# A change to a kernel

A Trainium2 kernel in Tile for eight cores. Each change is traced through the code before it is run; then its result is given, and at the end why.

## The inputs

From the reference program:

~~~python
D_MODEL = 1024
BATCH = 1
SEQ = 512
DEPTH = 2
GRID_W = 64
CTX_LEN = 256
N_MIXERS = 2
N_ATTN_LAYERS = (DEPTH + 1) // 2
N_SSM_LAYERS = DEPTH // 2
HEAD_DIM = 128
N_HEADS = D_MODEL // HEAD_DIM
N_KV_HEADS = 2
KV_REP = N_HEADS // N_KV_HEADS
Q_BLOCK = 128
ROPE_THETA = 10000.0
SSM_GROUP = 16
SSM_GROUPS = D_MODEL // SSM_GROUP
SSM_STATE = 64
STEP_MIN = 1e-3
STEP_MAX = 1e-1
D_FF = 2816
CONV_W = 3
N_MOD = 6
EPS = 1e-6
kernel_name = "hybrid_attn_s5_convffn_dit"
~~~

The reference program's inputs, by name, type and shape, before any split over the cores:

~~~text
x: bfloat16 [1, 512, 1024]
c: bfloat16 [1, 1024]
ctx: bfloat16 [1, 256, 1024]
c_ctx: bfloat16 [1024]
w_mod: bfloat16 [2, 1024, 6144]
b_mod: bfloat16 [2, 6144]
g_pre_mix: bfloat16 [2, 1024]
g_post_mix: bfloat16 [2, 1024]
g_pre_ffn: bfloat16 [2, 1024]
g_post_ffn: bfloat16 [2, 1024]
w_qkv: bfloat16 [1, 1024, 1536]
q_norm_g: bfloat16 [1, 128]
k_norm_g: bfloat16 [1, 128]
w_o: bfloat16 [1, 1024, 1024]
ssm_lambda_re: bfloat16 [1, 2, 64, 64]
ssm_lambda_im: bfloat16 [1, 2, 64, 64]
ssm_log_step: bfloat16 [1, 2, 64]
ssm_b_re: bfloat16 [1, 2, 64, 64, 16]
ssm_b_im: bfloat16 [1, 2, 64, 64, 16]
ssm_c_re: bfloat16 [1, 2, 64, 16, 64]
ssm_c_im: bfloat16 [1, 2, 64, 16, 64]
ssm_d: bfloat16 [1, 1024]
w_glu_a: bfloat16 [1, 1024, 1024]
w_glu_b: bfloat16 [1, 1024, 1024]
w_up: bfloat16 [2, 1024, 5632]
conv_w: bfloat16 [2, 3, 5632]
conv_b: bfloat16 [2, 5632]
w_down: bfloat16 [2, 2816, 1024]
~~~

## The kernel

This version passes the check below. Parts that the changes do not touch are left out, as marked.

~~~python
import math
import numpy as np
import concourse.bass as bass
from concourse import mybir
F32 = mybir.dt.float32
F16 = mybir.dt.float16
BF = mybir.dt.bfloat16
I32 = mybir.dt.int32
ACT = mybir.ActivationFunctionType
ALU = mybir.AluOpType
AX = mybir.AxisListType
GROUPS = [list(range(8))]
CORES = ("core_a", "core_b", "hbm")
EPS = 1e-6
KT = 8
NCTX, NLAT = 32, 64
FW = (128, 128, 96)
CTX, LAT = 0, 1
NS = (NCTX, NLAT)
def input_shard_spec():
    return {
        "c": (None, CORES),
# ... lines 23 to 34 left out
def _consts():
# ... lines 36 to 46 left out
    col = np.tile(np.arange(64, dtype=np.float32), 8)
# ... lines 48 to 54 left out
    c32 = np.concatenate([np.tile(pf[None], (64, 1)), np.tile(pb[None], (64, 1))]).astype(np.float32)
    return np.ascontiguousarray(c16), np.ascontiguousarray(c32)
class K:
    def __init__(self, tc, ins, out):
        self.tc, self.nc, self.ins, self.out = tc, tc.nc, ins, out
        self.uid = 0
        self.ut = {}
        self.pl, self.uid_mm = None, 0
        self.L = None
    def sync(self, inst, other):
        self.tc.add_manual_dep(
            inst.ins, other.ins.name,
            mybir.DependencyInfo(mybir.DependencyClass.Sync, mybir.DependencyReason.DATA), reason="gate")
    def table(self, name):
        self.nc.scalar.preload_act_table_set(name)
    def act(self, out, in_, func, **kw):
        return self.nc.scalar.activation(out, in_, func, **kw)
    def t(self, shape, dt, name, tag=None, pool=None, **kw):
        self.uid += 1
        pool = pool or self.sb
        return pool.tile(shape, dt, name=f"{name}_{self.uid}", tag=tag or f"{name}_{self.uid}", **kw)
    def rt(self, shape, dt, tag, pool=None):
        self.uid += 1
        return (pool or self.rot_pool).tile(shape, dt, name=f"{tag}_{self.uid}", tag=tag, bufs=2)
    def e2(self, shape, dt):
        self.uid += 1
        return self.E.tile(shape, dt, name=f"e2_{self.uid}", tag="e2", bufs=4)
    def ps(self):
        self.uid += 1
        if self.pl is not None and self.uid_mm % 7 >= 3:
            p = self.pl.tile([128, 512], F32, name=f"mx_{self.uid}", tag="mx", bufs=4)
        else:
            p = self.pp.tile([128, 512], F32, name=f"mm_{self.uid}", tag="mm", bufs=3)
        self.uid_mm += 1
        return p
    def ps2(self):
        self.uid += 1
        return self.pe.tile([128, 1024], F32, name=f"pair_{self.uid}", tag="pair", bufs=2)
    def psx(self):
        self.uid += 1
        return self.pp.tile([128, 512], F32, name=f"pre_{self.uid}", tag="pre", bufs=1)
    def psk(self):
        return self.ps()
    def coll(self, out, in_, kind, pat):
        with self.tc.collective(replica_groups=GROUPS, shared_outs=[out], sems=1) as cc:
            (r,) = cc.sems
            i = cc.remote_dma_broadcast_einops(out, in_, remote_sem=r, **{kind: pat})
            cc.wait_inc(r, i, acquire=[out])
    def block(self, outs):
        return self.tc.collective(replica_groups=GROUPS, shared_outs=outs, sems=len(outs))
    def send(self, cc, i, out, in_, kind):
        pat = {"repeat": "R p f -> S p R f", "rearrange": "R p S f -> S p R f"}[kind]
        n = cc.remote_dma_broadcast_einops(out, in_, remote_sem=cc.sems[i], **{kind: pat})
        cc.wait_inc(cc.sems[i], n, acquire=[out])
    def warm(self, n):
        p = self.psx()
        for _ in range(n):
            self.nc.tensor.matmul(p[:], lhsT=self.ones[:], rhs=self.wtile[:], start=True, stop=True)
    def allgather(self, out, in_):
        self.coll(out, in_, "repeat", "R p f -> S p R f")
    def alltoall(self, out, in_):
        self.coll(out, in_, "rearrange", "R p S f -> S p R f")
    def evac(self, i, out, in_):
        if i % 2 == 0:
            return self.nc.vector.tensor_copy(out, in_)
        return self.act(out, in_, ACT.Identity)
    def run(self):
        tc, nc = self.tc, self.nc
        E = mybir.EngineType
        with tc.sbuf_pool(name="sb", bufs=1) as self.sb, tc.sbuf_pool(name="rot", bufs=2) as self.rot_pool, \
                tc.psum_pool(name="pp", bufs=1) as self.pp, \
                tc.manual_schedule(engines={E.PE, E.DVE, E.Activation, E.SP, E.Pool}):
          with tc.sbuf_pool(name="early", bufs=1) as self.E, tc.psum_pool(name="pe", bufs=1) as self.pe:
            self.setup()
            self.entry()
            self.qkv()
            V, P = nc.vector, nc.gpsimd
            next(self.bc)
            next(self.bc)
            self.turn_weights(0, 0)
            next(self.bc)
            self.weights_sum(1)
            self.products(P, (2,))
            self.wo(LAT)
            bl = self.boundary(LAT, self.pwo[LAT], self.PM[0, 0], self.G[0, 1], self.S[0, 1], 0)
            self.drain(self.bc)
            self.gather_h(CTX)
            next(bl)
            self.turn_weights(0, 1)
            next(bl)
            self.turn_weights(1, 0)
            self.conv_cols()
            self.mod_gemv(1, 0, 6, self.wm1)
            next(bl)
            self.mod_copy()
            self.warm(3)
            self.drain(bl)
            self.warm(2)
            self.gather_h(LAT)
            self.mod_gather()
            self.turn_weights(1, 1)
            self.products(P, (3,))
            self.table("silu_and_others")
          with tc.sbuf_pool(name="late", bufs=1, reuse_waits="tile") as self.L, \
                  tc.psum_pool(name="pl", bufs=1, reuse_waits="tile") as self.pl:
            self.U = self.t([64, 8, 16, 16], F16, "U", pool=self.L)
            P.memset(self.U[:].rearrange("p a b c -> p (a b c)"), 0.0)
            self.drain(self.ffn_up(0, CTX))
            up = self.ffn_up(0, LAT)
            next(up)
            self.drain(self.ffn_down(0, CTX))
            self.mod_finish()
            self.drain(up)
            self.table("natural_log_exp_and_others")
            down = self.ffn_down(0, LAT)
            next(down)
            self.kernel(0, 0)
            self.kernel(1, 0)
            self.drain(down)
            ec = self.ffn_end(0, CTX)
            next(ec)
            next(ec)
            self.weights_sum(2)
            next(ec)
            self.kernel(2, 0)
            next(ec)
            self.kernel(3)
            self.drain(ec)
            el = self.ffn_end(0, LAT)
            next(el)
            next(el)
# ... lines 186 to 203 left out
            self.warm(10)
            self.drain(self.ffn_up(1, LAT))
            self.table("natural_log_exp_and_others")
            self.drain(self.ffn_down(1, LAT))
            self.warm(5)
            self.drain(self.ffn_end(1, LAT))
    def drain(self, g):
        for _ in g:
            pass
    def load(self, out, in_, gate=None, eng=None):
        d = (eng or self.nc.sync).dma_start(out=out, in_=in_)
        if gate is not None:
            self.sync(d, gate)
        return d
    def setup(self):
        nc, ins, t = self.nc, self.ins, self.t
        self.pid = pid = nc.sync.partition_id()
        n16, n32 = _consts()
        k16, k32 = nc.inline_tensor(n16, name="k16"), nc.inline_tensor(n32, name="k32")
        self.H = H = (slice(0, 64), slice(64, 128))
        aq, gq = nc.scalar, nc.gpsimd
        self.ones = t([128, 128], BF, "ones")
        nc.vector.memset(self.ones[:], 1.0)
# ... lines 227 to 231 left out
        self.cvec = t([128, 2], BF, "cvec")
        self.load(self.cvec[:, 0:1], ins["c_ctx"].rearrange("(p f) -> p f", f=1), eng=aq)
        self.load(self.cvec[:, 1:2], ins["c"].rearrange("o (p f) -> p (o f)", f=1), eng=aq)
        wm0 = self.wm0 = t([128, 6144], BF, "wm0", tag="wm")
        self.load(wm0[:, 0:2048], ins["w_mod"][0][:, 0:2048])
        self.lst = t([128, 8], BF, "lst")
        self.lam = t([128, 2, 8], BF, "lam")
        self.c32 = t([128, n32.shape[1]], F32, "c32", pool=self.E)
        for d in range(2):
            for i, nm in enumerate(("ssm_lambda_im", "ssm_lambda_re")):
                self.load(self.lam[H[d], 1 - i, :], ins[nm][0][d].rearrange("g n -> n g"), eng=gq)
        for d in range(2):
            self.load(self.lst[H[d], :], ins["ssm_log_step"][0][d:d + 1, :].to_broadcast([64, 8]), eng=aq)
# ... lines 245 to 259 left out
        self.rope = t([128, 1024], F16, "rope", pool=self.E)
# ... lines 261 to 263 left out
    def columns_mm(self):
        nc = self.nc
        p = self.pcol = self.ps2()
        nc.tensor.matmul(p[:, 0:96], lhsT=self.vr1[:], rhs=self.ident[0:96, 0:96], start=True, stop=True)
        nc.tensor.matmul(p[:, 128:195], lhsT=self.vr2[:], rhs=self.ident[0:67, 0:67], start=True, stop=True)
    def columns_copy(self):
        nc, t, p = self.nc, self.t, self.pcol
        self.bT = t([128, 2, 6, 8], F32, "bT")
        self.act(self.bT[:].rearrange("p l m k -> p (l m k)"), p[:, 0:96], ACT.Identity)
        self.gT = t([128, 67], F32, "gT")
        self.act(self.gT[:], p[:, 128:195], ACT.Identity)
        self.gq = t([128, 2], F32, "gq")
        nc.vector.tensor_scalar(self.gq[:, 0:1], self.gT[:, 64:65], 128 ** -0.5, None, ALU.mult)
        nc.vector.tensor_copy(self.gq[:, 1:2], self.gT[:, 65:66])
        self.gd = self.gT[:, 66:67]
    def g(self, kind, l):
        o = 16 * kind + 8 * l
        return self.gT[:, o:o + 8]
    def load_qk(self, gate):
        ins, t, pid = self.ins, self.t, self.pid
        self.wqkv = t([128, KT, 3, 128], BF, "wqkv", pool=self.E)
        wq = ins["w_qkv"][0].rearrange("(k p) n -> p k n", p=128)
        kv = (pid // 4) * 128
        for i, o in ((1, kv + 1024), (0, pid * 128)):
            self.load(self.wqkv[:, :, i, :], wq[:, :, bass.ds(o, 128)], gate)
        for i in range(2):
            for d in range(2):
                self.load(self.crow[:, i, d, :], ins[("ssm_c_re", "ssm_c_im")[i]][0][d].rearrange("g c n -> (g c) n"), gate)
    def load_raw(self):
        for i in range(2):
            for d in range(2):
                self.load(self.raw[self.H[d], i], self.ins[("ssm_b_re", "ssm_b_im")[i]][0][d].rearrange("g n c -> n g c"), eng=self.nc.gpsimd)
    def bulk(self, gate):
        nc, ins, t, pid, H = self.nc, self.ins, self.t, self.pid, self.H
# ... lines 298 to 307 left out
        self.wm1 = self.t([128, 6144], BF, "wm1", tag="wm")
# ... lines 309 to 315 left out
    def load_ffn(self, l, gate):
        ins, t, pid = self.ins, self.t, self.pid
        wu = t([128, KT, 2, 352], BF, "wu", tag="wu")
        src = ins["w_up"][l].rearrange("(k p) n -> p k n", p=128)
        for h in (1, 0):
            self.load(wu[:, :, h, :], src[:, :, bass.ds(pid * 352 + 2816 * h, 352)], gate)
        wd = t([128, 3, 1024], BF, "wd", tag="wd")
        self.load(wd[:, 0:2, :], ins["w_down"][l][0:256, :].rearrange("(k p) n -> p k n", p=128), gate)
        self.load(wd[0:96, 2, :], ins["w_down"][l][256:352, :], gate)
        self.wu.append(wu)
        self.wd.append(wd)
    def conv_cols(self):
        nc = self.nc
        self.cv = self.t([128, 48], F32, "cv")
        p = self.psx()
        nc.tensor.matmul(p[:, 0:48], lhsT=self.vr3[:], rhs=self.ident[0:48, 0:48], start=True, stop=True)
        nc.vector.tensor_copy(self.cv[:], p[:, 0:48])
    def entry(self):
        nc, t, H = self.nc, self.t, self.H
        V = nc.vector
# ... lines 336 to 345 left out
        W = t([128, 3, 8], F32, "ssw", pool=self.E)
# ... lines 347 to 381 left out
        for s in range(2):
            n = NS[s]
            a = self.rt([128, KT * n], F16, "zm%d" % n)
            V.tensor_tensor(a[:].rearrange("p (k n) -> p k n", n=n), px[s][:, 0:KT * n].rearrange("p (k n) -> p k n", n=n), rbs[s][:].unsqueeze(1).to_broadcast([128, KT, n]), ALU.mult)
            xr.append(a)
            if s == 0:
                V.tensor_scalar(k, f0, 12582912.0, 12582912.0, ALU.add, ALU.subtract)
        V.tensor_sub(f0, f0, k)
        self.columns_copy()
        self.x = [t([128, KT * n], F32, "x0", tag="x%d" % s, bufs=2) for s, n in enumerate(NS)]
        self.act(mag[:], mag[:], ACT.Exp)
        self.table("silu_and_others")
        for s in range(2):
            self.act(self.x[s][:], px[s][:, 0:KT * NS[s]], ACT.Identity)
        self.mod_finish()
        G, S = self.G[0, 0], self.S[0, 0]
        self.ev = [t([128, 8, KT * n], F16, "ev", tag="ev%d" % s) for s, n in enumerate(NS)]
        with self.block([self.ev[0][:], self.ev[1][:]]) as cc:
            for s in range(2):
                n = NS[s]
                v3 = lambda a: a.rearrange("p (k n) -> p k n", n=n)
                bk = lambda a: a[:, s, :].unsqueeze(2).to_broadcast([128, KT, n])
                h = t([128, KT, n], F16, "h", tag="h%d" % s, bufs=2)
                V.tensor_tensor(v3(xr[s][:]), v3(xr[s][:]), bk(G), ALU.mult)
                V.tensor_tensor(h[:], v3(xr[s][:]), bk(S), ALU.add)
                self.send(cc, s, self.ev[s][:], h[:].rearrange("p k n -> p (k n)"), "repeat")
        inside = 2 * math.pi * (1.0 - 4e-7)
        self.act(f1, f0, ACT.Abs)
        self.act(f0, f0, ACT.Sin, scale=inside)
        self.act(f1, f1, ACT.Sin, scale=-inside, bias=self.eps[:, 2:3])
        self.table("natural_log_exp_and_others")
        self.pole_powers()
    def mod_gemv(self, l, m0, m1, wm):
        nc = self.nc
        p = self.psx()
        pv = p[:, 0:(m1 - m0) * 16].rearrange("p (c s) -> p c s", s=2)
        for c in range((m1 - m0) * 8):
            o = (m0 * 8 + c) * 128
            nc.tensor.matmul(pv[:, c, :], lhsT=wm[:, o:o + 128], rhs=self.silu[:], start=True, stop=True)
        self.pend = (l, m0, m1, pv)
    def mod_copy(self):
        l, m0, m1, pv = self.pend
        mine = self.t([128, 2, (m1 - m0) * 8], F32, "modp")
        cp = self.nc.vector.tensor_copy(mine[:], pv.rearrange("p c s -> p s c"))
        self.pend = (l, m0, m1, mine)
        return cp
    def mod_gather(self):
        l, m0, m1, mine = self.pend
        every = self.t([128, 8, 2 * (m1 - m0) * 8], F32, "mode", tag="mode")
        self.allgather(every[:], mine[:].rearrange("p s c -> p (s c)"))
        self.pend = (l, m0, m1, every)
    def mod_send(self):
        cp = self.mod_copy()
        self.mod_gather()
        return cp
    def mod_finish(self):
        nc, t = self.nc, self.t
# ... lines 439 to 445 left out
            self.pre_vec(l, 0)
        if m0 <= 4 < m1:
            self.pre_vec(l, 1)
        for i, m in ((0, 2), (1, 5)):
            if m0 <= m < m1:
                pm = self.PM[l, i] = t([128, 2, 8], F32, "PM")
                for s in range(2):
                    nc.vector.tensor_mul(pm[:, s], self.modT[:, l, s, m, :], self.g(1 + 2 * i, l))
    def pre_vec(self, l, i):
        nc = self.nc
        g = self.G[l, i] = self.t([128, 2, 8], F32, "G")
        for s in range(2):
            nc.vector.scalar_tensor_tensor(g[:, s], self.modT[:, l, s, 3 * i + 1, :], 1.0, self.g(2 * i, l), ALU.add, ALU.mult)
        self.S[l, i] = self.modT[:, l, :, 3 * i, :]
    def rsqrt(self, out, in_, scale, eps=0):
        P = in_.shape[0]
        w = in_.shape[1]
        ln = self.e2([P, w], F32) if w >= 256 else self.rt([P, w], F32, "ln%d" % w)
        self.act(ln[:], in_, ACT.Ln, scale=scale, bias=self.eps[0:P, eps:eps + 1])
        return self.act(out, ln[:], ACT.Exp, scale=-0.5)
    def qkv(self):
        nc, t = self.nc, self.t
        self.qT, self.kT = [None, None], [None, None]
        self.v = t([128, 6, 128], BF, "v", pool=self.E)
        def proj(s, which, p):
            n = NS[s]
            ev = self.ev[s][:].rearrange("p r (k n) -> p r k n", n=n)
            for k in range(KT):
                i = nc.tensor.matmul(p[:, 0:8 * n].rearrange("p (r n) -> p r n", n=n), lhsT=self.wqkv[:, k, which, :], rhs=ev[:, :, k, :], start=(k == 0), stop=(k == KT - 1))
            return i
        vt = t([128, 768], BF, "vt", pool=self.E)
        def values(s):
            p = self.ps()
            proj(s, 2, p)
            o, w = (0, 256) if s == CTX else (256, 512)
            self.act(vt[:, o:o + w], p[:, 0:w], ACT.Identity)
        def turn_values(a, b):
            if True:
                p = self.ps()
                for j in range(a, b):
                    nc.tensor.matmul(p[:, 128 * (j - a):128 * (j - a) + 128], lhsT=vt[:, 128 * j:128 * j + 128], rhs=self.ident, start=True, stop=True)
                self.evac(1 if a else 0, self.v[:, a:b, :].rearrange("p a b -> p (a b)"), p[:, 0:128 * (b - a)])
        def square(p):
            sq = self.rt([128, 512], BF, "sq", self.E)
            self.act(sq[:], p, ACT.Square)
            return sq
        def stat(sq):
            p2 = self.ps()
            nc.tensor.matmul(p2[:], lhsT=self.ones[:], rhs=sq[:], start=True, stop=True)
            rb = self.e2([128, 512], F32)
            self.rsqrt(rb[:], p2[:], 1.0 / 128)
            return rb
        def norm(p, which, rb, N):
            qn = t([128, N], F16, "qn", pool=self.E)
            nc.vector.scalar_tensor_tensor(qn[:], p, self.gq[:, which:which + 1], rb, ALU.mult, ALU.mult)
            return qn
        def rope(qn):
            p3 = self.ps()
            nc.tensor.matmul(p3[:], lhsT=self.rotm, rhs=qn[:], start=True, stop=True)
            a = self.rt([128, 512], F16, "ra", self.E)
            b = self.rt([128, 512], F16, "rbb", self.E)
            nc.vector.tensor_mul(a[:], qn[:], self.cos)
            nc.vector.tensor_mul(b[:], p3[:], self.sin)
            q = t([128, 512], F16, "qr", pool=self.E)
            nc.vector.tensor_add(q[:], a[:], b[:])
            return q
        def diag(m):
            nc.vector.reciprocal(m[:, 2:3], m[:, 1:2])
            dg = self.rt([128, 128], F16, "dgp", self.E)
            nc.vector.tensor_scalar(dg[:], self.ident, m[:, 2:3], None, ALU.mult)
            return dg
        def soften(pr, m, p):
            self.act(pr, p, ACT.Exp, bias=m[:, 0:1], accum_out=m[:, 1:2])
        send = [t([128, 8, n], BF, "os", pool=self.E) for n in NS]
        self.orecv = [t([128, 8, n], BF, "or") for n in NS]
        pc = self.ps()
        self.bulk(proj(CTX, 1, pc[:, 0:256]))
        proj(CTX, 0, pc[:, 256:512])
        sc = square(pc[:, 0:512])
        pl = [self.ps2(), self.ps2()]
        proj(LAT, 1, pl[0][:, 0:512])
        rc = stat(sc)
        sk = square(pl[0][:, 0:512])
        self.kT[CTX] = norm(pc[:, 0:256], 1, rc[:, 0:256], 256)
        self.qT[CTX] = norm(pc[:, 256:512], 0, rc[:, 256:512], 256)
        values(CTX)
        rk = stat(sk)
        self.output_matrix()
        proj(LAT, 0, pl[1][:, 0:512])
        psc = self.psx()
        mc = [self.rt([128, 3], F32, "mx", self.E) for _ in range(2)]
        cs = [slice(256 * i, 256 * i + 256) for i in range(2)]
        prc = t([128, 512], F16, "prc", pool=self.E)
        for i in range(2):
            nc.tensor.matmul(psc[:, cs[i]], lhsT=self.qT[CTX][:, 128 * i:128 * i + 128], rhs=self.kT[CTX][:], start=True, stop=True)
        turn_values(0, 2)
        sq = square(pl[1][:, 0:512])
        kn = norm(pl[0][:, 0:512], 1, rk[:], 512)
        self.kT[LAT] = rope(kn)
        for i in range(2):
            nc.vector.tensor_reduce(mc[i][:, 0:1], psc[:, cs[i]], axis=AX.X, op=ALU.max, negate=True)
        rq = stat(sq)
        for i in range(2):
            soften(prc[:, cs[i]], mc[i], psc[:, cs[i]])
        values(LAT)
        qn = norm(pl[1][:, 0:512], 0, rq[:], 512)
        self.qT[LAT] = rope(qn)
        dc = [diag(m) for m in mc]
        p = self.ps()
        for i in range(4):
            nc.tensor.matmul(p[:, 128 * i:128 * i + 128], lhsT=prc[:, 128 * i:128 * i + 128], rhs=dc[i // 2][:], start=True, stop=True)
        pTc = t([128, 4, 128], F16, "pTc", pool=self.E)
        self.act(pTc[:].rearrange("p a b -> p (a b)"), p[:], ACT.Identity)
        turn_values(2, 6)
        self.input_matrix()
        self.products(nc.gpsimd, (0, 1))
        ms, prs, pts, sp = {}, {}, {}, {}
        def scores(i):
            q = self.qT[LAT][:, 128 * i:128 * i + 128]
            p = sp[i] = self.ps2()
            nc.tensor.matmul(p[:, 256:512], lhsT=q, rhs=self.kT[CTX][:], start=True, stop=True)
            nc.tensor.matmul(p[:, 512:1024], lhsT=q, rhs=self.kT[LAT][:], start=True, stop=True)
        def peak(i):
            m = ms[i] = self.rt([128, 3], F32, "mx", self.E)
            nc.vector.tensor_reduce(m[:, 0:1], sp[i][:, 256:1024], axis=AX.X, op=ALU.max, negate=True)
        def turn(i, dg):
            pts[i] = [self.ps(), self.ps()]
            for j in range(6):
                nc.tensor.matmul(pts[i][j // 3][:, 128 * (j % 3):128 * (j % 3) + 128], lhsT=prs[i][:, 128 * j:128 * j + 128], rhs=dg[:], start=True, stop=True)
        def mix_ctx():
            p = self.psx()
            for i in range(2):
                for kt in range(2):
                    nc.tensor.matmul(p[:, 128 * i:128 * i + 128], lhsT=self.v[:, kt, :], rhs=pTc[:, 2 * i + kt, :], start=(kt == 0), stop=(kt == 1))
            self.act(send[CTX][:].rearrange("p a b -> p (a b)"), p[:, 0:256], ACT.Identity)
            self.alltoall(self.orecv[CTX][:], send[CTX][:])
        def copy_out(i, j):
            if i not in pTs:
                pTs[i] = self.rt([128, 6, 128], F16, "pT", self.E)
            self.evac(j, pTs[i][:, 3 * j:3 * j + 3, :].rearrange("p a b -> p (a b)"), pts[i][j][:, 0:384])
        def mix(i):
            p = po[i] = self.psx()
            for kt in range(6):
                nc.tensor.matmul(p[:, 0:128], lhsT=self.v[:, kt, :], rhs=pTs[i][:, kt, :], start=(kt == 0), stop=(kt == 5))
        def leave(i):
            self.act(send[LAT][:, 2 * i:2 * i + 2, :].rearrange("p a b -> p (a b)"), po[i][:, 0:128], ACT.Identity)
        pTs, po = {}, {}
        scores(0)
        scores(1)
        peak(0)
        mix_ctx()
        self.mod_gemv(0, 2, 6, self.wm0)
        for i in range(6):
            if i < 4:
                pr = prs[i] = self.rt([128, 768], F16, "pr", self.E)
                soften(pr[:], ms[i], sp[i][:, 256:1024])
            if 1 <= i < 5:
                copy_out(i - 1, 1)
            if i >= 2:
                leave(i - 2)
            if i < 3:
                peak(i + 1)
            if i < 4:
                dg = diag(ms[i])
            if 1 <= i < 5:
                copy_out(i - 1, 0)
            if i == 0:
                self.load(self.wm1[:], self.ins["w_mod"][1], self.mod_send())
            if i < 2:
                scores(i + 2)
            if i < 4:
                turn(i, dg)
            if 1 <= i < 5:
                mix(i - 1)
            if i == 3:
                self.pwo = [None, None]
                pc = self.ps()
                self.wo(CTX, pc, 0)
        self.alltoall(self.orecv[LAT][:], send[LAT][:])
        self.wo(CTX, pc, 1)
        self.mod_finish()
        self.weights_sum(0)
        self.bc = self.boundary(CTX, self.pwo[CTX], self.PM[0, 0], self.G[0, 1], self.S[0, 1], 0)
    def wo(self, s, p=None, half=None):
        nc = self.nc
        n = NS[s]
        p = p or self.ps()
        for m in range(8) if half is None else range(4 * half, 4 * half + 4):
            for k in range(KT):
                nc.tensor.matmul(p[:, m * n:(m + 1) * n], lhsT=self.wo_w[:, k, 128 * m:128 * m + 128], rhs=self.orecv[s][:, k, :], start=(k == 0), stop=(k == KT - 1))
        self.pwo[s] = p[:, 0:8 * n]
    def stat(self, sq, n, eps=0):
        nc = self.nc
        p = self.ps()
        for k in range(KT):
            nc.tensor.matmul(p[:, 0:n], lhsT=self.ones[:], rhs=sq[:, k * n:(k + 1) * n], start=(k == 0), stop=(k == KT - 1))
        rb = self.rt([128, n], BF, "rstd%d" % n)
        self.rsqrt(rb[:], p[:, 0:n], 1.0 / 1024, eps)
        return rb
    def boundary(self, s, z, PM, G, S, eps):
        nc, t = self.nc, self.t
        n = NS[s]
        v3 = lambda a: a.rearrange("p (k n) -> p k n", n=n)
        bk = lambda a: a[:, s, :].unsqueeze(2).to_broadcast([128, KT, n])
        bt = lambda a: a.unsqueeze(1).to_broadcast([128, KT, n])
        sq = self.rt([128, KT * n], BF, "bsq%d" % n)
        self.act(sq[:], z, ACT.Square)
        zm = self.rt([128, KT * n], BF, "zm%d" % n)
        nc.vector.tensor_tensor(v3(zm[:]), v3(z), bk(PM), ALU.mult)
        yield 1
        rb = self.stat(sq, n, eps)
        yield 1
        nc.vector.tensor_tensor(v3(zm[:]), v3(zm[:]), bt(rb[:]), ALU.mult)
        xn = t([128, KT * n], F32, "xn", tag="x%d" % s, bufs=2)
        nc.vector.tensor_add(xn[:], self.x[s][:], zm[:])
        self.x[s] = xn
        sq2 = self.rt([128, KT * n], BF, "bsq%d" % n)
        self.act(sq2[:], xn[:], ACT.Square)
        yield 1
        xg = self.rt([128, KT * n], BF, "zm%d" % n)
        nc.vector.tensor_tensor(v3(xg[:]), v3(xn[:]), bk(G), ALU.mult)
        rb2 = self.stat(sq2, n)
        nc.vector.tensor_tensor(v3(xg[:]), v3(xg[:]), bt(rb2[:]), ALU.mult)
        self.h = t([128, KT, n], F16, "h", tag="h%d" % s, bufs=2)
        nc.vector.tensor_tensor(self.h[:], v3(xg[:]), bk(S), ALU.add)
    def gather_h(self, s):
        n = NS[s]
        ev = self.t([128, 8, KT * n], F16, "ev", tag="ev%d" % s)
        self.allgather(ev[:], self.h[:].rearrange("p k n -> p (k n)"))
        self.ev[s] = ev
    def ffn_up(self, l, s):
        nc, t = self.nc, self.t
        n = NS[s]
        N = 8 * n
        ev = self.ev[s][:].rearrange("p r (k n) -> p r k n", n=n)
        ut = self.ut[s] = t([128, 3, N], BF, "ut", tag="ut%d" % s)
        todo = []
        def gate(ft, ys):
            w = FW[ft]
            eng = nc.gpsimd if s == LAT and ft == 0 else nc.vector
            sl = self.rt([128, N], F32, "sl")
            self.act(sl[0:w], ys[0][0:w], ACT.Silu)
            eng.tensor_mul(ut[0:w, ft, :], sl[0:w], ys[1][0:w])
        for ft in range(3):
            w = FW[ft]
            ys = []
            for h in (1, 0):
                p = self.ps()
                for k in range(KT):
                    mm = nc.tensor.matmul(p[0:w, 0:N].rearrange("p (r n) -> p r n", n=n), lhsT=self.wu[l][:, k, h, 128 * ft:128 * ft + w], rhs=ev[:, :, k, :], start=(k == 0), stop=(k == KT - 1))
                    if l == 0 and s == LAT and ft == 0 and h == 1 and k == 0:
                        self.late_loads(mm)
                col = lambda tap: self.cv[0:w, 24 * h + 8 * ft + tap:24 * h + 8 * ft + tap + 1]
                y = self.rt([128, N], F32, "y%d" % h)
                self.act(y[0:w], p[0:w, 0:N], ACT.Identity, scale=col(3 * l + 1), bias=col(6 + l))
                nc.vector.scalar_tensor_tensor(y[0:w, 1:N], p[0:w, 0:N - 1], col(3 * l), y[0:w, 1:N], ALU.mult, ALU.add)
                nc.vector.scalar_tensor_tensor(y[0:w, 0:N - 1], p[0:w, 1:N], col(3 * l + 2), y[0:w, 0:N - 1], ALU.mult, ALU.add)
                ys.append(y)
                if ft and h == 1:
                    gate(ft - 1, prev)
# ... lines 706 to 709 left out
    def late_loads(self, gate):
        ins, t = self.ins, self.t
        self.wg = []
        for nm in ("w_glu_b", "w_glu_a"):
            w = t([128, 8, 1024], BF, "wg", **(dict(tag="w16") if nm == "w_glu_a" else dict(pool=self.L)))
            src = ins[nm][0].rearrange("(k p) n -> p k n", p=128)
            for h in range(2):
                self.load(w[:, 4 * h:4 * h + 4], src[:, 4 * h:4 * h + 4], gate)
            self.wg.insert(0, w)
    def ffn_down(self, l, s):
        nc, t = self.nc, self.t
        n = NS[s]
        N = 8 * n
# ... lines 723 to 725 left out
        def mm(m, fts):
            if m not in p:
                p[m] = self.ps()
            for ft in fts:
                w = FW[ft]
                nc.tensor.matmul(p[m][:, 0:N], lhsT=self.wd[l][0:w, ft, 128 * m:128 * m + 128], rhs=self.ut[s][0:w, ft, :], start=(ft == 0), stop=(ft == 2))
            if 2 in fts:
                self.evac(1 if s == CTX else m + 1, snd[m // 4][:, :, m % 4, :], p[m][:, 0:N].rearrange("p (r n) -> p r n", n=n))
# ... lines 734 to 749 left out
    def ffn_end(self, l, s):
# ... lines 751 to 756 left out
        if l == 0:
            if s == CTX:
                self.u = []
            yield 0
            yield from self.boundary(s, p[:, 0:8 * n], self.PM[0, 1], self.G[1, 0], self.S[1, 0], 0)
            u = t([128, 8, n], F16, "u", pool=self.L)
            self.alltoall(u[:], self.h[:])
            self.u.append(u)
            return
        v3 = lambda a: a.rearrange("p (k n) -> p k n", n=n)
        z = p[:, 0:8 * n]
        sq = self.rt([128, KT * n], BF, "bsq%d" % n)
        self.act(sq[:], z, ACT.Square)
        zm = self.rt([128, KT * n], BF, "zm%d" % n)
        nc.vector.tensor_tensor(v3(zm[:]), v3(z), self.PM[1, 1][:, s, :].unsqueeze(2).to_broadcast([128, KT, n]), ALU.mult)
        rb = self.stat(sq, n)
        xb = self.rt([128, KT * n], BF, "bsq%d" % n)
        allx = [t([64, 8, 512], BF, "allx", tag=tg) for tg in ("w16", "wm")]
        out = self.out[0].rearrange("(r t) d -> t r d", r=8)
        with self.block([a[:] for a in allx]) as cc:
            for half in range(2):
                h = slice(256 * half, 256 * half + 256)
                nc.vector.tensor_tensor(v3(zm[:, h]), v3(zm[:, h]), rb[:].unsqueeze(1).to_broadcast([128, 4, n]), ALU.mult)
                nc.vector.tensor_add(xb[:, h], self.x[s][:, h], zm[:, h])
                p = self.ps()
                for k in range(4):
                    kk = 4 * half + k
                    nc.tensor.matmul(p[0:64, 128 * k:128 * k + 128], lhsT=xb[:, kk * n:(kk + 1) * n], rhs=self.ident, start=True, stop=True)
                fin = self.rt([64, 512], BF, "sl")
                self.evac(1, fin[:], p[0:64, :])
# ... lines 787 to 789 left out
    def reduce_turns(self, out, in_, w, m=1.0):
        V = self.nc.vector
        k = self.t([128, w], F32, "pk", pool=self.E)[:]
        if m == 1.0:
            V.tensor_scalar(k, in_, 12582912.0, 12582912.0, ALU.add, ALU.subtract)
        else:
            V.tensor_scalar(k, in_, m, 12582912.0, ALU.mult, ALU.add)
            V.tensor_scalar(k, k, 12582912.0, None, ALU.subtract)
        V.scalar_tensor_tensor(out, in_, m, k, ALU.mult, ALU.subtract)
    def pole_powers(self):
        nc, t, H = self.nc, self.t, self.H
        V = nc.vector
        PW = self.PW = t([128, 2, 8, 34], F32, "PW")
        V.tensor_mul(PW[:, 0], self.mag[:], self.ang[:, 1, :, 0:34])
        V.tensor_mul(PW[:, 1], self.mag[:], self.ang[:, 0, :, 0:34])
        f = self.f = t([128, 8, 8], F32, "ff")
        a_re, a_im, den, nr, fr, fi, t1, t2 = (f[:, i] for i in range(8))
        for d in range(2):
            V.tensor_copy(f[H[d], 0:2], PW[H[d], :, :, (1, 16)[d]])
        lre, lim = self.lam[:, 0], self.lam[:, 1]
        V.tensor_mul(t1, lre, lre)
# ... lines 811 to 817 left out
        V.tensor_add(fr, t1, t2)
        V.tensor_mul(t1, nr, lim)
        V.tensor_mul(fr, fr, den)
        V.tensor_sub(fi, fi, t1)
        V.tensor_mul(fi, fi, den)
    def input_matrix(self):
        t, raw, H = self.t, self.raw, self.H
        V = self.nc.vector
        bx = self.rt([128, 2, 2, 8, 16], F32, "y0")
        BX = self.BX = t([128, 2, 2, 8, 16], F16, "BX")
        for i in range(2):
            for r in range(2):
                V.tensor_tensor(bx[:, i, r], raw[:, r], self.f[:, 4 + i].unsqueeze(2).to_broadcast([128, 8, 16]), ALU.mult)
        V.tensor_sub(BX[:, 0, 0], bx[:, 0, 0], bx[:, 1, 1])
        V.tensor_add(BX[:, 0, 1], bx[:, 0, 1], bx[:, 1, 0])
        V.tensor_copy(BX[:, 1, 1], BX[:, 0, 0])
        V.tensor_scalar(BX[:, 1, 0], BX[:, 0, 1], -1.0, None, ALU.mult)
        BZ = self.BZ = t([128, 2, 2, 8, 16], F16, "BZ")
        V.memset(BZ[:], 0.0)
        for d in range(2):
            V.tensor_copy(BZ[H[d], d], BX[H[d], 0])
    def output_matrix(self):
        nc = self.nc
        CX = self.CX = self.t([128, 2, 2, 8, 16], F16, "CX")
        p = self.ps()
        for r in range(2):
            nc.tensor.matmul(p[:, 128 * r:128 * r + 128], lhsT=self.crow[:, r].rearrange("p a b -> p (a b)"), rhs=self.ident, start=True, stop=True)
        for (i, r), q, sg in (((0, 0), 0, 1.0), ((0, 1), 1, -1.0), ((1, 0), 1, -1.0), ((1, 1), 0, -1.0)):
            nc.vector.tensor_scalar(CX[:, i, r].rearrange("p a b -> p (a b)"), p[:, 128 * q:128 * q + 128], sg, None, ALU.mult)
        self.Kall = self.t([16, 8, 496], F16, "Kall")
        self.Wc = self.t([128, 2, 8, 18, 16], F16, "Wc")
        self.WT = self.t([128, 2, 8, 2, 128], F16, "WT")
        self.q = {}
    def products(self, eng, chunks, which=range(4)):
        for b in chunks:
            gs = slice(2 * b, 2 * b + 2)
            for w in which:
                X, r = (self.CX, self.BX)[w // 2], w % 2
                a, n = ((0, 18), (18, 16))[w // 2]
                self.q[b, w] = []
                for i in range(2):
                    q = self.t([128, 2, 18, 16], F16, "q", tag="q", bufs=16)
                    eng.tensor_tensor(q[:, :, 0:n], X[:, i, r][:, gs, :].unsqueeze(2).to_broadcast([128, 2, n, 16]), self.PW[:, i, gs, a:a + n].unsqueeze(3).to_broadcast([128, 2, n, 16]), ALU.mult)
                    self.q[b, w].append(q)
    def weights_sum(self, b):
        for r in range(2):
            q = self.q[b, r]
            self.nc.vector.tensor_tensor(self.Wc[:, r, 2 * b:2 * b + 2], q[0][:], q[1][:], ALU.add)
    def turn_weights(self, b, r):
        p = self.psk()
        q = self.q[b, 2 + r]
        for g in range(2):
            for h in range(2):
                for i in range(2):
                    self.nc.tensor.matmul(p[:, 128 * (2 * g + h):128 * (2 * g + h) + 128], lhsT=q[i][:, g, 8 * h:8 * h + 8, :].rearrange("p a b -> p (a b)"), rhs=self.ident, start=(i == 0), stop=(i == 1))
        self.act(self.WT[:, r, 2 * b:2 * b + 2].rearrange("p a b c -> p (a b c)"), p[:], ACT.Identity)
    def kernel(self, g, e=1):
        p = self.psk()
        for lo, hi, terms in ((0, 240, ((1, 32),)), (240, 256, ((1, 272), (0, 0))), (256, 496, ((0, 16),))):
            mm = [(d, o, r) for d, o in terms for r in range(2)]
            for i, (d, o, r) in enumerate(mm):
                self.nc.tensor.matmul(p[0:16, lo:hi], lhsT=self.BZ[:, d, r, g, :], rhs=self.Wc[:, r, g].rearrange("p a b -> p (a b)")[:, o:o + hi - lo], start=(i == 0), stop=(i == len(mm) - 1))
        self.evac(1 - e, self.Kall[:, g, :], p[0:16, 0:496])
    def scan_coefficients(self):
        V, H = self.nc.vector, self.H
        D0 = self.D0 = self.t([128, 2, 2, 4, 48], F32, "D0")
        for d, i in ((0, 16), (1, 1)):
            for r in range(2):
                for b in range(2):
                    V.tensor_copy(D0[H[d], b, r], self.mag[H[d], 4 * b:4 * b + 4, i:i + 1].to_broadcast([64, 4, 48]))
        V.memset(D0[:].rearrange("p a b c d -> p (a b c) d")[:, :, 0:1], 0.0)
    def toeplitz(self):
        M = self.M = self.t([128, 8, 512], F16, "ev", tag="ev1")[:].rearrange("p a (b c) -> p (a b c)", b=2).rearrange("p (h g c) -> p h g c", h=2, g=8)
        for j in range(16):
            self.load(M[(j % 8) * 16:(j % 8) * 16 + 16, j // 8], self.Kall[:, :, (15 - j) * 16:(15 - j) * 16 + 256])
    def ssm(self):
        nc, t, H = self.nc, self.t, self.H
        V = nc.vector
        uc, ul = (u[:].rearrange("p a b -> p (a b)") for u in self.u)
        U = self.U
        e = 0
        for u, q in ((uc, slice(0, 16)), (ul, slice(32, 64))):
            u3 = u.rearrange("p (q j) -> p q j", j=16)
            for jb in range(4):
                p = self.ps()
                for jj in range(4):
                    last = nc.tensor.matmul(p[q, 128 * jj:128 * jj + 128], lhsT=u3[:, :, 4 * jb + jj], rhs=self.ident, start=True, stop=True)
                self.evac(e, U[q, :, 4 * jb:4 * jb + 4, :].rearrange("p g j c -> p j g c"), p[q].rearrange("p (j g c) -> p j g c", g=8, c=16))
                e += 1
        self.load_ffn(1, last)
        ub = t([128, 8, 2, 96], F16, "ub", tag="dr1", bufs=2, pool=self.L)
        for gb in range(4):
            p = self.ps()
            for gg in range(2):
                for h in range(2):
                    i = 2 * gg + h
                    nc.tensor.matmul(p[:, 96 * i:96 * i + 96], lhsT=U[:, 2 * gb + gg, 8 * h:8 * h + 8, :].rearrange("p a b -> p (a b)"), rhs=self.perm[0:64, :], start=True, stop=True)
            self.evac(gb, ub[:, 2 * gb:2 * gb + 2].rearrange("p a b c -> p (a b c)"), p[:, 0:384])
        Y = t([32, 16, 8, 16], BF, "Y", tag="ds", bufs=2, pool=self.L)
        St = t([128, 2, 8, 32], F16, "St", pool=self.L)
        pv = []
        for b in range(2):
            p = self.ps()
            for r in range(2):
                for g in range(4):
                    for d in range(2):
                        for h in range(2):
                            o = 192 * r + 48 * g
                            nc.tensor.matmul(p[H[d], o:o + 48], lhsT=self.WT[:, r, 4 * b + g, h, 64 * d:64 * d + 64], rhs=ub[:, 4 * b + g, h, 48 * d:48 * d + 48], start=(h == 0), stop=(h == 1))
            pv.append(p)
        po = [self.ps() for _ in range(4)]
        out = lambda g: po[g // 2][0:32, 256 * (g % 2):256 * (g % 2) + 256]
        for g in range(8):
# ... lines 931 to 934 left out
        P = nc.gpsimd
        def unturn(E, b, v):
            gs = slice(4 * b, 4 * b + 4)
            ga, gb, gg = (self.rt([128, 2, 4, 48], F32, tg) for tg in ("y0", "y1", "sl"))
            rot = lambda a: a[:, gs].unsqueeze(1).to_broadcast([128, 2, 4, 48])
            E.tensor_tensor(ga[:], v, rot(self.C_rot), ALU.mult)
            E.tensor_tensor(gb[:], v, rot(self.S_rot), ALU.mult)
            E.tensor_tensor(gg[:, 0], ga[:, 0], gb[:, 1], ALU.add)
            E.tensor_tensor(gg[:, 1], ga[:, 1], gb[:, 0], ALU.subtract)
            return gg
        def scan(b, gg):
            hs[b] = self.rt([128, 2, 4, 48], F32, "hs", self.L)
            V.tensor_tensor_scan(fl(hs[b][:]), fl(self.D0[:, b]), fl(gg[:]), 0.0, ALU.mult, ALU.add)
        def turned(b, E):
            gs = slice(4 * b, 4 * b + 4)
            ha, hb = (self.rt([128, 2, 4, 32], F32, "h%d" % i, self.L) for i in range(2))
            for r in (1, 0):
                E.tensor_tensor(hb[:, r], hs[b][:, r, :, 15:47], self.S_rot[:, gs, 15:47], ALU.mult)
                V.tensor_tensor(ha[:, 1 - r], hs[b][:, 1 - r, :, 15:47], self.C_rot[:, gs, 15:47], ALU.mult)
            return ha, hb
        def states(b, ha, hb):
            gs = slice(4 * b, 4 * b + 4)
            for r, op in ((0, ALU.subtract), (1, ALU.add)):
                for d in range(2):
                    o = St[H[d], r, gs, :] if d == 0 else St[H[d], r, gs, ::-1]
                    V.tensor_tensor(o, ha[H[d], r], hb[H[d], 1 - r], op)
        def finish(b):
            for g in range(4 * b, 4 * b + 4):
                for r in range(2):
                    nc.tensor.matmul(out(g), lhsT=St[:, r, g, :], rhs=self.Wc[:, r, g, 1:17, :].rearrange("p a b -> p (a b)"), start=False, stop=(r == 1 and g % 2 == 1))
            for i in range(2):
                g = 4 * b + 2 * i
                self.evac(i, Y[:, :, g:g + 2, :].rearrange("p j g c -> p g j c"), po[2 * b + i][0:32, :].rearrange("p (g j c) -> p g j c", g=2, c=16))
# ... lines 968 to 982 left out
        py = self.ps()
# ... lines 984 to 987 left out
        gs = self.rt([128, 8, 64], BF, "bsq64")
# ... lines 989 to 1011 left out
    def glu_end(self):
        self.drain(self.boundary(LAT, self.z2[:], self.PM[1, 0], self.G[1, 1], self.S[1, 1], 1))
        self.gather_h(LAT)
def kernel(tc, ins, outs):
    K(tc, ins, outs[0]).run()
~~~

## The check

Each version is built for the chip and then run in the instruction-level simulator with its race detector on. The run must end, and the outputs must be finite and agree with the reference within bounds. A version can fail by a data race, a semaphore race, a deadlock, NaN or inf, wrong values, a read of memory that it has not written, or a refusal by the build. The simulator fills memory that was never written with NaN and refuses most reads of bytes that still belong to an earlier tile. Tile gives a tile its slot at its first write; tiles of one tag take their slots in the order in which the code first writes them, while other ready work may be reordered; a deadlock over slots is found when the kernel is built.

## Change 1, to the kernel above

~~~diff
--- before.py
+++ after.py
@@ -134,7 +134,7 @@
             self.turn_weights(0, 0)
             next(self.bc)
             self.weights_sum(1)
-            self.products(P, (2,))
+            self.pool_products(4)
             self.wo(LAT)
             bl = self.boundary(LAT, self.pwo[LAT], self.PM[0, 0], self.G[0, 1], self.S[0, 1], 0)
             self.drain(self.bc)
@@ -153,7 +153,7 @@
             self.gather_h(LAT)
             self.mod_gather()
             self.turn_weights(1, 1)
-            self.products(P, (3,))
+            self.pool_products(4)
             self.table("silu_and_others")
           with tc.sbuf_pool(name="late", bufs=1, reuse_waits="tile") as self.L, \
                   tc.psum_pool(name="pl", bufs=1, reuse_waits="tile") as self.pl:
@@ -467,10 +467,10 @@
         nc, t = self.nc, self.t
         self.qT, self.kT = [None, None], [None, None]
         self.v = t([128, 6, 128], BF, "v", pool=self.E)
-        def proj(s, which, p):
+        def proj(s, which, p, ks=range(KT)):
             n = NS[s]
             ev = self.ev[s][:].rearrange("p r (k n) -> p r k n", n=n)
-            for k in range(KT):
+            for k in ks:
                 i = nc.tensor.matmul(p[:, 0:8 * n].rearrange("p (r n) -> p r n", n=n), lhsT=self.wqkv[:, k, which, :], rhs=ev[:, :, k, :], start=(k == 0), stop=(k == KT - 1))
             return i
         vt = t([128, 768], BF, "vt", pool=self.E)
@@ -524,41 +524,38 @@
         sc = square(pc[:, 0:512])
         pl = [self.ps2(), self.ps2()]
         proj(LAT, 1, pl[0][:, 0:512])
+        sk = square(pl[0][:, 0:512])
         rc = stat(sc)
-        sk = square(pl[0][:, 0:512])
+        self.output_matrix()
+        self.input_matrix()
+        self.todo = [(b, w) for b in range(4) for w in range(4)]
+        self.pool_products(4)
+        proj(LAT, 0, pl[1][:, 0:512], range(0, 4))
+        rk = stat(sk)
+        proj(LAT, 0, pl[1][:, 0:512], range(4, 8))
         self.kT[CTX] = norm(pc[:, 0:256], 1, rc[:, 0:256], 256)
         self.qT[CTX] = norm(pc[:, 256:512], 0, rc[:, 256:512], 256)
-        values(CTX)
-        rk = stat(sk)
-        self.output_matrix()
-        proj(LAT, 0, pl[1][:, 0:512])
+        sq = square(pl[1][:, 0:512])
+        kn = norm(pl[0][:, 0:512], 1, rk[:], 512)
+        rq = stat(sq)
+        self.kT[LAT] = rope(kn)
         psc = self.psx()
         mc = [self.rt([128, 3], F32, "mx", self.E) for _ in range(2)]
         cs = [slice(256 * i, 256 * i + 256) for i in range(2)]
         prc = t([128, 512], F16, "prc", pool=self.E)
         for i in range(2):
             nc.tensor.matmul(psc[:, cs[i]], lhsT=self.qT[CTX][:, 128 * i:128 * i + 128], rhs=self.kT[CTX][:], start=True, stop=True)
-        turn_values(0, 2)
-        sq = square(pl[1][:, 0:512])
-        kn = norm(pl[0][:, 0:512], 1, rk[:], 512)
-        self.kT[LAT] = rope(kn)
+        qn = norm(pl[1][:, 0:512], 0, rq[:], 512)
+        values(CTX)
+        pv = self.ps()
+        proj(LAT, 2, pv, range(0, 4))
+        self.qT[LAT] = rope(qn)
+        proj(LAT, 2, pv, range(4, 8))
+        self.act(vt[:, 256:768], pv[:], ACT.Identity)
         for i in range(2):
             nc.vector.tensor_reduce(mc[i][:, 0:1], psc[:, cs[i]], axis=AX.X, op=ALU.max, negate=True)
-        rq = stat(sq)
         for i in range(2):
             soften(prc[:, cs[i]], mc[i], psc[:, cs[i]])
-        values(LAT)
-        qn = norm(pl[1][:, 0:512], 0, rq[:], 512)
-        self.qT[LAT] = rope(qn)
-        dc = [diag(m) for m in mc]
-        p = self.ps()
-        for i in range(4):
-            nc.tensor.matmul(p[:, 128 * i:128 * i + 128], lhsT=prc[:, 128 * i:128 * i + 128], rhs=dc[i // 2][:], start=True, stop=True)
-        pTc = t([128, 4, 128], F16, "pTc", pool=self.E)
-        self.act(pTc[:].rearrange("p a b -> p (a b)"), p[:], ACT.Identity)
-        turn_values(2, 6)
-        self.input_matrix()
-        self.products(nc.gpsimd, (0, 1))
         ms, prs, pts, sp = {}, {}, {}, {}
         def scores(i):
             q = self.qT[LAT][:, 128 * i:128 * i + 128]
@@ -572,7 +569,14 @@
             pts[i] = [self.ps(), self.ps()]
             for j in range(6):
                 nc.tensor.matmul(pts[i][j // 3][:, 128 * (j % 3):128 * (j % 3) + 128], lhsT=prs[i][:, 128 * j:128 * j + 128], rhs=dg[:], start=True, stop=True)
-        def mix_ctx():
+        def turn_ctx():
+            p = self.ps()
+            for i in range(4):
+                nc.tensor.matmul(p[:, 128 * i:128 * i + 128], lhsT=prc[:, 128 * i:128 * i + 128], rhs=dc[i // 2][:], start=True, stop=True)
+            pTc = t([128, 4, 128], F16, "pTc", pool=self.E)
+            self.act(pTc[:].rearrange("p a b -> p (a b)"), p[:], ACT.Identity)
+            return pTc
+        def mix_ctx(pTc):
             p = self.psx()
             for i in range(2):
                 for kt in range(2):
@@ -591,14 +595,17 @@
             self.act(send[LAT][:, 2 * i:2 * i + 2, :].rearrange("p a b -> p (a b)"), po[i][:, 0:128], ACT.Identity)
         pTs, po = {}, {}
         scores(0)
+        peak(0)
         scores(1)
-        peak(0)
-        mix_ctx()
-        self.mod_gemv(0, 2, 6, self.wm0)
+        dc = [diag(m) for m in mc]
+        turn_values(0, 2)
+        turn_values(2, 6)
         for i in range(6):
             if i < 4:
                 pr = prs[i] = self.rt([128, 768], F16, "pr", self.E)
                 soften(pr[:], ms[i], sp[i][:, 256:1024])
+            if i == 0:
+                pTc = turn_ctx()
             if 1 <= i < 5:
                 copy_out(i - 1, 1)
             if i >= 2:
@@ -609,12 +616,18 @@
                 dg = diag(ms[i])
             if 1 <= i < 5:
                 copy_out(i - 1, 0)
+            if i == 1:
+                self.load(self.wm1[:], self.ins["w_mod"][1], self.mod_send())
             if i == 0:
-                self.load(self.wm1[:], self.ins["w_mod"][1], self.mod_send())
+                self.pool_products(2)
+                mix_ctx(pTc)
+                self.mod_gemv(0, 2, 6, self.wm0)
             if i < 2:
                 scores(i + 2)
             if i < 4:
                 turn(i, dg)
+            if i == 1:
+                self.pool_products(2)
             if 1 <= i < 5:
                 mix(i - 1)
             if i == 3:
@@ -839,7 +852,7 @@
     def output_matrix(self):
         nc = self.nc
         CX = self.CX = self.t([128, 2, 2, 8, 16], F16, "CX")
-        p = self.ps()
+        p = self.psx()
         for r in range(2):
             nc.tensor.matmul(p[:, 128 * r:128 * r + 128], lhsT=self.crow[:, r].rearrange("p a b -> p (a b)"), rhs=self.ident, start=True, stop=True)
         for (i, r), q, sg in (((0, 0), 0, 1.0), ((0, 1), 1, -1.0), ((1, 0), 1, -1.0), ((1, 1), 0, -1.0)):
@@ -848,17 +861,18 @@
         self.Wc = self.t([128, 2, 8, 18, 16], F16, "Wc")
         self.WT = self.t([128, 2, 8, 2, 128], F16, "WT")
         self.q = {}
-    def products(self, eng, chunks, which=range(4)):
-        for b in chunks:
-            gs = slice(2 * b, 2 * b + 2)
-            for w in which:
-                X, r = (self.CX, self.BX)[w // 2], w % 2
-                a, n = ((0, 18), (18, 16))[w // 2]
-                self.q[b, w] = []
-                for i in range(2):
-                    q = self.t([128, 2, 18, 16], F16, "q", tag="q", bufs=16)
-                    eng.tensor_tensor(q[:, :, 0:n], X[:, i, r][:, gs, :].unsqueeze(2).to_broadcast([128, 2, n, 16]), self.PW[:, i, gs, a:a + n].unsqueeze(3).to_broadcast([128, 2, n, 16]), ALU.mult)
-                    self.q[b, w].append(q)
+    def products(self, eng, b, w):
+        gs = slice(2 * b, 2 * b + 2)
+        X, r = self.CX if w < 2 else self.BX, w % 2
+        a, n = ((0, 18), (18, 16))[w // 2]
+        self.q[b, w] = []
+        for i in range(2):
+            q = self.t([128, 2, 18, 16], F16, "q", tag="q", bufs=16)
+            eng.tensor_tensor(q[:, :, 0:n], X[:, i, r][:, gs, :].unsqueeze(2).to_broadcast([128, 2, n, 16]), self.PW[:, i, gs, a:a + n].unsqueeze(3).to_broadcast([128, 2, n, 16]), ALU.mult)
+            self.q[b, w].append(q)
+    def pool_products(self, n):
+        for _ in range(n):
+            self.products(self.nc.gpsimd, *self.todo.pop(0))
     def weights_sum(self, b):
         for r in range(2):
             q = self.q[b, r]
~~~

### Trace

1. The diff, hunk by hunk.
   - `run`: two `self.products(P, (b,))` calls become `self.pool_products(4)`. Tag `q`, 16 slots, Pool engine.
   - `proj` gains `ks`. Start and stop still follow `k`.
   - First half of `qkv`: `square(pl[0])` moves above `stat(sc)`. `output_matrix`, `input_matrix` and the first four products move up. LAT projections are split around `stat(sk)` and `rope(qn)`. `turn_values`, `dc` and the context turn leave this region. Tags `mm`(3), `pair`(2), `pre`(1), `sq`(2), `e2`(4), `mx`(2), `dgp`(2).
   - `turn_ctx` and `mix_ctx(pTc)` become functions.
   - `peak(0)` moves between `scores(0)` and `scores(1)`. `dc` follows, then both `turn_values`.
   - Loop: `turn_ctx`, products, `mix_ctx` and `mod_gemv` go to trip 0, `mod_send` to trip 1, two more products to trip 1.
   - `output_matrix` takes `psx` instead of `ps`. `products` handles one `(b, w)`. `pool_products` pops `self.todo`.

2. Product counting. `todo` has 16 entries. The pops are 4 (b=0), 2 (b=1, w 0,1), 2 (b=1, w 2,3), 4 (b=2), 4 (b=3), 16 in all, so `pop(0)` never meets an empty list. `self.q = {}` is set in `output_matrix`, before the first pop. `X, r = self.CX if w < 2 else self.BX, w % 2` parses as a pair of the chosen matrix and `w % 2`. Tag `q`: b=0 and b=1 make 16 tiles and fill the slots. The 17th belongs to b=2 and can take a slot of b=0, w=0; `weights_sum(0)`, a Vector pair at the end of `qkv`, reads that. The later ones of b=2 can take the slots returned by `weights_sum(0)`, `turn_weights(0, 0)` and `weights_sum(1)`, all written above the call. Only Pool waits there, and that work needs nothing from b=2. No cycle.

3. Moved reads of inputs. `input_matrix` reads `raw`, `f` and `PW`'s companions. `f` comes from `pole_powers`, called at the end of `entry`. `raw` is written by `load_raw`, whose call is in a left-out part; `bulk` and `entry` both still precede the new place. `crow` is written in `load_qk`, whose call is likewise not shown. The new reader of `CX` and `BX` on Pool follows their Vector writers, and Tile adds the waits.

4. The `mm` slots in the first half. In order of first write: pc, stat rc, stat rk, stat rq, kT rope, values(CTX), pv, qT rope, two `turn_values`, `turn_ctx`. The fourth, rq, can take rc's slot, freed by its Ln. The slots for kT rope, values(CTX), pv and qT rope come back through the two CTX norms, which release pc's, are written before `kn` on Vector and need only `rc`, through the Ln of rk and of rq, and through `nc.vector.tensor_mul(b[:], p3[:], self.sin)` for kT rope's. Each reader is earlier work.

   Does interleaving `stat(sk)` inside the open group on `pl[1]` clear its bits? The Trainium skill (PSUM) confines a starting matmul's clearing to its own 2 KiB bank and written quadrants, and `stat` writes another bank, so the partial sum stands.

5. Tags `sq` and `e2`. The third `sq` takes sc's slot after `stat(sc)`. For `e2` the writes run ln, rc, ln, rk, ln, rq. The third ln takes the first ln's slot, and rq can take the second ln's, which the Exp of rk has read before. Both are closed by earlier instructions.

6. Tag `pre`. `output_matrix`'s bank is freed by its four `tensor_scalar` reads; `psc` follows. `mix_ctx` takes it after both softens, and `mod_gemv` takes it after `mix_ctx`'s Identity. In trip 1 `mix(0)` takes it after `mod_copy` inside `mod_send`, written above `mix`. `pair`: `scores(0)` and `scores(1)` take the slots of `pl[0]` and `pl[1]`, last read by `kn` and `qn`, both earlier on Vector.

7. Tag `mx`, two slots. The tiles come from `mc = [self.rt([128, 3], F32, "mx", self.E) for _ in range(2)]` and from `m = ms[i] = self.rt([128, 3], F32, "mx", self.E)` in `peak`. Both use pool `self.E`, and `rt` passes `bufs=2`.
   - First write 1: `tensor_reduce(mc[0][:, 0:1], psc...)`, slot 0.
   - First write 2: the same for `mc[1]`, slot 1.
   - First write 3: `peak(0)`, needing a slot from `mc[0]` or `mc[1]`.

   Are the two `mc` tiles finished at that point? `soften` reads column 0 and writes column 1 on ACT. Then `diag` does `nc.vector.reciprocal(m[:, 2:3], m[:, 1:2])` and reads `m[:, 2:3]`. After the change the order is `scores(0)`, `peak(0)`, `scores(1)`, `dc = [diag(m) for m in mc]`. So both `mc` tiles still have Vector accesses to come when `peak(0)` is reached, and a tile's release depends on all of its accessors. The old code had `dc` above `peak(0)`.

8. Can Vector run the `diag` work first? `run` opens `tc.manual_schedule(engines={E.PE, E.DVE, E.Activation, E.SP, E.Pool})`, which names Vector. Its instructions then stand in written order: `peak(0)`'s reduce is in front of the `reciprocal` calls. `peak(0)` waits for a release of `mc`; the release waits for `diag`; `diag` sits behind `peak(0)` on the same engine. No other free slot exists, because both `mx` slots are `mc`'s. If ready work were allowed to pass on Vector, `diag` has no need of `peak(0)` and the knot would open; the manual schedule speaks against that.

9. The rest of `mx`. `peak(1)` in trip 0 would take `mc[1]`'s slot, after `dc`. `peak(2)` in trip 1 takes `ms[0]`'s, after `diag(ms[0])` in trip 0. `peak(3)` takes `ms[1]`'s after trip 1's diag. Only the first trip past `mc` breaks the pattern.

10. Tag `dgp`: dc0 and dc1 fill both. Trip 0's `diag(ms[0])` takes dc0's slot after `turn_ctx` on PE, written above it. Trip 1's takes dc1's, likewise. The two `turn(0)` banks follow `turn_ctx`; `turn(1)` can take the slots of `turn_ctx` and of one of the two `pts[0]` banks, whose `copy_out` calls are both written above it. `dc` is a closure name bound before `turn_ctx` runs. These places hold.

11. Weighing. Steps 2 to 6, 9 and 10 leave nothing. Step 7 gives a third `mx` tile written while both slots are held by tiles whose last readers come later on the same ordered engine. That does not depend on timing, and would be met when slots are assigned in the build, before any data is compared. The forecast is a deadlock over the `mx` slots. The remaining doubt is whether the builder lets Vector work pass a blocked instruction.

Verdict before the run: it deadlocks (chance of passing: 6 in 100).

### Result

The version deadlocked.

~~~text
concourse.bass_interp.DeadlockException: Deadlock detected!
Tile mx_118_543 (needed by I-544, InstTensorReduce from kernel.py::567) is waiting for a slot of tag 'mx' of pool 'early' (bufs=2); all of that tag's slots are held by mx_107_501, mx_108_502.
If the tiles on a line above must be live at the same time, raise bufs= for their tag or give some of them another tag.
Core 0, ins I-548, InstReciprocal from kernel.py::513 deadlocked waiting for instruction I-544, InstTensorReduce from kernel.py::567 to start in instruction I-548
Core 0, ins I-550, InstTensorScalarPtr from kernel.py::515 deadlocked waiting for instruction I-548, InstReciprocal from kernel.py::513 to complete in instruction I-550
Core 0, ins I-551, InstReciprocal from kernel.py::513 deadlocked waiting for instruction I-550, InstTensorScalarPtr from kernel.py::515 to start in instruction I-551
Core 0, ins I-553, InstTensorScalarPtr from kernel.py::515 deadlocked waiting for instruction I-551, InstReciprocal from kernel.py::513 to complete in instruction I-553
Core 0, ins I-553, InstTensorScalarPtr from kernel.py::515 deadlocked waiting for instruction I-550, InstTensorScalarPtr from kernel.py::515 to start in instruction I-553
Core 0, ins I-557, InstTensorCopy from kernel.py::119 deadlocked waiting for instruction I-553, InstTensorScalarPtr from kernel.py::515 to start in instruction I-557
Core 0, ins I-565, InstActivation from kernel.py::71 deadlocked waiting for instruction I-544, InstTensorReduce from kernel.py::567 to complete in instruction I-565
Core 0, ins I-567, InstMatmult from kernel.py::575 deadlocked waiting for instruction I-550, InstTensorScalarPtr from kernel.py::515 to complete in instruction I-567
Core 0, ins I-568, InstMatmult from kernel.py::575 deadlocked waiting for instruction I-550, InstTensorScalarPtr from kernel.py::515 to complete in instruction I-568
Core 0, ins I-568, InstMatmult from kernel.py::57
~~~

## Trying a fix

Steps 7 and 8 found this: mx_118_543 is the tile of `peak(0)`, written by I-544; mx_107_501 and mx_108_502 are the `mc` pair; the reciprocals I-548 and I-551 are their `diag` calls. Both must precede `peak(0)` on Vector, which costs no extra slot.

~~~diff
--- before.py
+++ after.py
@@ -596,7 +596,7 @@
         pTs, po = {}, {}
         scores(0)
+        dc = [diag(m) for m in mc]
         peak(0)
         scores(1)
-        dc = [diag(m) for m in mc]
         turn_values(0, 2)
         turn_values(2, 6)
~~~

The `diag` calls need only the two softens, which need only `psc` and the first reductions, all written earlier. Their last reads of `mc` then precede `peak(0)`, so a slot of `mx` comes free. Two `dgp` tiles are still written before trip 0's, and no tile or byte is added. The `q`, `mm` and `pre` orders stay as traced. The left-out loads of `raw` and `crow`, or a fault that the deadlock hid, remain the risk; a pass is likely. Chance of passing: 87 in 100.

The patched version passed the check.

The pass confirms that moving `dc` ahead of `peak(0)` cures the deadlock, in the check and not on a chip. "Both must precede `peak(0)`" is too strong. `peak(0)` needs one slot, so one of the two `diag` calls above it would release enough, and `peak(1)` comes after the other. More `bufs=` for `mx`, or another tag, is the cure that the message offers. The patch gives up placing the reduce of `peak(0)` ahead of the context `diag` calls on Vector, so that reduce now also comes after the context softens on ACT; `peak(0)` still precedes `scores(1)`.

## Why change 1 failed

The deciding rule comes from the message together with the code: all slots of a tag are held by tiles whose last accesses stand later on the same engine, which `tc.manual_schedule` keeps in written order. The kernel before the change used the same tag with the same two slots, but its `dc` stood above `peak(0)`, so the slots were returned first.

On a chip. The build stops while the instructions are being ordered, so no program exists and nothing reaches a chip.

The trace in hindsight. Step 7 decided it. Step 8's doubt, whether Vector lets ready work pass, is settled by the message: the first reciprocal waits for the reduce of `peak(0)` to start.

Step 1 is false in a detail: it says that `turn_ctx` and `mix_ctx(pTc)` become functions, but `mix_ctx` was a function before the change and only gains an argument. Step 3 is false in a detail too. It says "`input_matrix` reads `raw`, `f` and `PW`'s companions"; that function reads `raw` and `self.f`, and `PW` is read in `products`. The finding depends on neither.

The counts hold on recount: 16 pops, the 17th `q` tile able to reuse a slot of b=0, w=0, and the `mm`, `e2` and `dgp` orders. Step 3 also leaned on unprinted calls of `load_raw` and `load_qk`. The patched version passed, so the check met no second fault behind the first.

To carry over. When a reordering moves the first write of a tile ahead of the last accesses of other tiles of its tag, count the live tiles of that tag against `bufs`. If no slot is free, check that at least one of them can be released without work that stands behind the new write on its in-order engine, or that depends on that write through another engine.
